# A change to a kernel

A Trainium2 kernel in Tile. Each change is traced through the code before it is run; then its result is given, and at the end why.

## The inputs

From the reference program:

~~~python
D_MODEL = 2048
BATCH = 1
SEQ = 256
DEPTH = 1
MIX_WIDTH = D_MODEL
DIFF_WIDTH = MIX_WIDTH // 2
MLA_WIDTH = MIX_WIDTH - DIFF_WIDTH
DH_DIFF = 64
DV_DIFF = 2 * DH_DIFF
H_DIFF = DIFF_WIDTH // DV_DIFF
QK_NOPE = 128
QK_ROPE = 64
QK_HEAD = QK_NOPE + QK_ROPE
V_MLA = 128
H_MLA = MLA_WIDTH // V_MLA
Q_LORA = 512
KV_LORA = 256
ROPE_THETA = 10000.0
D_FF = ((8 * D_MODEL + 3 * 256 - 1) // (3 * 256)) * 256
REL_BUCKETS = 32
REL_MAX_DIST = 128
Q_BLOCK = 128
EPS = 1e-6
Q_DIFF_COLS = H_DIFF * 2 * DH_DIFF
K_DIFF_COLS = H_DIFF * 2 * DH_DIFF
V_DIFF_COLS = H_DIFF * DV_DIFF
IN_COLS = Q_DIFF_COLS + K_DIFF_COLS + V_DIFF_COLS + Q_LORA + KV_LORA + QK_ROPE
CONV_WIDTH = D_MODEL // 2
CONV_K = 3
HEAD_DIM = 128
ATTN_WIDTH = D_MODEL // 2
N_HEADS = ATTN_WIDTH // HEAD_DIM
D_FF_2 = 4 * D_MODEL
BLOCK_Q = 128
SPLIT_SIZES = (CONV_WIDTH, CONV_WIDTH, CONV_WIDTH,
               ATTN_WIDTH, ATTN_WIDTH, ATTN_WIDTH,
               N_HEADS, D_MODEL, D_MODEL)
def setup_inputs(seed=0):
    out = dict(first_inputs(seed))
    for name, value in second_inputs(seed + 1).items():
        if name != "x":
            out[name + "_2"] = value
    return out
def setup_inputs(seed=0):
    import zlib
    import numpy as np
    out = dict(_drawn_inputs(seed))
    spreads = {}
    factors = {'g_norm1': 8.0,
     'g_q_diff': 8.0,
     'g_k_diff': 8.0,
     'lambda_vecs': 8.0,
     'g_subln': 8.0,
     'g_q_a': 8.0,
     'g_kv_a': 8.0,
     'g_q_mla': 8.0,
     'g_k_mla': 8.0,
     'g_norm2': 6.931,
     'g_mix_2': 3.077,
     'b_gate_2': 8.0,
     'g_mlp_2': 15.387,
     'g_final_2': 7.314,
     'b_f_2': 4.275}
    for name, (base, spread) in spreads.items():
        noise = np.random.default_rng([zlib.crc32(name.encode()), seed]).standard_normal(out[name].shape)
        drawn = base * np.exp(spread * noise) if base else spread * noise
        out[name] = __import__('jax').numpy.asarray(drawn.astype(out[name].dtype))
    for name, factor in factors.items():
        out[name] = (out[name] * factor).astype(out[name].dtype)
    return out
~~~

## The kernel

This version passes the check below. Parts that the changes do not touch are left out, as marked.

~~~python
import math
from collections import deque
from contextlib import ExitStack
import numpy as np
import concourse.bass as bass
import concourse.tile as tile
from concourse import mybir
F32 = mybir.dt.float32
F32R = mybir.dt.float32r
AF = mybir.ActivationFunctionType
ALU = mybir.AluOpType
AX = mybir.AxisListType
P = 128
S = 256
D = 2048
EPS = 1e-6
H = 8
LAMBDA_INIT = 0.8 - 0.6 * math.exp(-0.3 * 0)
# ... lines 19 to 28 stand in the diff
    cst[:, C_ID:C_ID + P] = np.eye(P)
    cst[:, C_TRI:C_TRI + P] = i[:, None] <= i[None, :]
    cst[:, C_ONE:C_ONE + P] = 1.0
    cst[:, C_CAUS:C_CAUS + P] = np.where(i[None, :] <= i[:, None], 0.0, -1e30)
    pos = np.arange(S, dtype=np.float32)
    inv = (np.float32(1.0) / np.float32(10000.0) ** (np.arange(0, 64, 2, dtype=np.float32) / np.float32(64)))
    ang = (pos[:, None] * inv.astype(np.float32)[None, :]).astype(np.float32)
# ... lines 36 to 47 left out
class Buffers:
    def __init__(self, pool, shape, n, name, dtype=F32):
        self.pool, self.shape, self.name, self.dtype = pool, shape, name, dtype
        self.q, self.at, self.low, self.count, self.closing = deque(range(n)), {}, n, 0, None
    def get(self, dtype=None):
        assert self.q, f"out of {self.name}"
        i = self.q.popleft()
        self.low = min(self.low, len(self.q))
        self.count += 1
        if not isinstance(i, int):
            self.at[id(i)] = i, i
            return i
        t = self.pool.tile(self.shape, dtype or self.dtype, name=f"{self.name}{i}_{self.count}", tag=f"{self.name}{i}")
        self.at[id(t)] = i, t
        return t
    def put(self, t):
        i = self.at.pop(id(t))[0]
        if self.closing and not isinstance(i, int):
            self.check()
        else:
            self.q.append(i)
    def lend(self, views):
        self.q.extend(views)
    def retire(self, then):
        self.q = deque(i for i in self.q if isinstance(i, int))
        self.closing = then
        self.check()
    def check(self):
        if self.closing and all(isinstance(i, int) for i, _ in self.at.values()):
            self.closing()
            self.closing = None
class Banks:
    def __init__(self, banks, name):
        self.q, self.name, self.low = deque(banks), name, len(banks)
    def get(self):
        assert self.q, f"out of {self.name}"
        v = self.q.popleft()
        self.low = min(self.low, len(self.q))
        return v
    def put(self, v):
        self.q.append(v)
class Task:
# ... lines 90 to 97 left out
    def drain(self):
        while not self.done:
            self.step()
class Chunk:
    def __init__(self, w, row, nkt, col, n, lhs, done, need=None, after=None):
        self.w, self.row, self.nkt, self.col, self.n = w, row, nkt, col, n
# ... lines 104 to 110 stand in the diff
        m = per(i)
        out += o[:m]
        o = o[m:]
        out.append(w)
    return out + o
class Kernel:
    def __init__(self, tc, I, out, ctx):
        self.tc, self.nc, self.I, self.out = tc, tc.nc, I, out
        pool = ctx.enter_context(tc.tile_pool(name="sb", bufs=1))
        psum = ctx.enter_context(tc.tile_pool(name="ps", bufs=1, space=bass.MemoryType.PSUM))
        dram = ctx.enter_context(tc.tile_pool(name="dr", bufs=1, space=bass.MemoryType.DRAM))
        self.pool, self.dram = pool, dram
# ... lines 123 to 129 stand in the diff
        self.tp = Banks(banks[4:6], "transpose banks")
        self.att = Banks(banks[6:8], "attention banks")
        self.cst = pool.tile([P, N_CST], F32, name="cst")
        self.ident = self.cst[:, C_ID:C_ID + P]
        self.ones = self.cst[:, C_ONE:C_ONE + P]
# ... lines 135 to 142 stand in the diff
        return self.pool.tile([P, n], F32, name=name or f"sm{self.small_n}")
    def task(self, gen):
        t = Task(gen)
        self.side.append(t)
        return t
    def tick(self):
        for t in list(self.side):
            t.step()
        self.side = [t for t in self.side if not t.done]
    def drain(self, *tasks):
        for t in tasks:
            t.drain()
    def mm(self, out, lhsT, rhs, start=True, stop=True):
        self.nc.tensor.matmul(out, lhsT, rhs, start=start, stop=stop)
    def tr(self, out, in_):
        n = in_.shape[0]
        self.nc.tensor.transpose(out, in_, self.cst[:n, C_ID:C_ID + n])
    def rsqrt(self, out, ss, n, scale=None):
        nc = self.nc
        w = out.shape[-1]
        k = 1.0 if scale is None else 1.0 / scale ** 2
        nc.vector.tensor_scalar(out, ss, k / n, k * EPS, op0=ALU.mult, op1=ALU.add)
        nc.gpsimd.tensor_tensor(out, out, self.mhalf[:, :w], op=ALU.pow)
    @staticmethod
    def actv(slot):
        return slot.rearrange("p (h k t) -> p h k t", h=2, k=4)
# ... lines 169 to 337 stand in the diff
        nc = self.nc
        if sec in (2, 5):
# ... lines 340 to 345 stand in the diff
            nc.vector.tensor_tensor(self.gt(k0 // 4), ps, bb, op=ALU.add)
            self.nats.put(bb)
        else:
            for j in range(nkt):
                self.mm(ps[:, j:j + 1], acc[:, j * P:(j + 1) * P], self.ones[:, 0:1])
            b = self.colB[:, 16 * sec + k0:16 * sec + k0 + nkt]
            dst = self.mod[:, sec, k0:k0 + nkt]
            nc.vector.tensor_tensor(dst, ps[:, :nkt], b, op=ALU.add)
            if sec in (1, 4):
                gr = R_G1 if sec == 1 else R_G2
                nc.vector.scalar_tensor_tensor(dst, dst, 1.0, self.colA[:, gr + k0:gr + k0 + nkt],
# ... lines 357 to 362 stand in the diff
        nc = self.nc
        v = self.actv(slot)
        if scale is None:
            a, b = kts[0], kts[-1] + 1
            src = ps[:, :(b - a) * P].rearrange("p (k t) -> p k t", t=P)
            nc.scalar.copy(v[:, 0, a:b], src)
            nc.vector.tensor_tensor(v[:, 1, a:b], src, v[:, 0, a:b].bitcast(F32), op=ALU.subtract)
            return
        for i, kt in enumerate(kts):
            src = ps[:, i * P:(i + 1) * P]
            nc.scalar.activation(v[:, 0, kt], src, AF.Copy, scale=scale(kt))
            nc.vector.scalar_tensor_tensor(v[:, 1, kt], src, scale(kt), v[:, 0, kt].bitcast(F32),
                                           op0=ALU.mult, op1=ALU.subtract)
    def tr4(self, nat):
        ps = self.tp.get()
        for j in range(4):
            self.tr(ps[:, j * P:(j + 1) * P], nat[:, j * P:(j + 1) * P])
        return ps
    def nat_to_T(self, nat, slot, delay=1):
        for _ in range(delay):
            yield
        ps = self.tr4(nat)
        self.put_T(slot, ps)
        self.tp.put(ps)
    def sq_sum(self, src, out):
        j = self.nats.get()
        self.nc.scalar.activation(j[:, :src.shape[-1]], src, AF.Square, accum_out=out)
        self.nats.put(j)
    def norm(self, t, hT, gain=None, mod=None, prep=None):
        nc = self.nc
        ss, r = self.nss[:, t:t + 1], self.nr[:, t:t + 1]
        nc.vector.tensor_reduce(ss, self.ssp[:, t, :], axis=AX.X, op=ALU.add)
        self.rsqrt(r, ss, D)
        yield
        pend = []
        for c in range(5):
            if c < 4:
                xn = self.nats.get()
                xs = self.x[:, t, c * 512:(c + 1) * 512]
                if gain is not None:
# ... lines 403 to 405 left out
                pend.append(xn)
            if c > 0:
# ... lines 408 to 410 left out
                if mod is None:
                    self.put_T(slot, ps)
                else:
                    a, sh = mod
                    for j in range(4):
                        kt = 4 * (c - 1) + j
                        src, dst = ps[:, j * P:(j + 1) * P], xn[:, j * P:(j + 1) * P]
                        if j % 2:
                            nc.scalar.activation(dst, src, AF.Identity, scale=a[:, kt:kt + 1], bias=sh[:, kt:kt + 1])
                        else:
                            nc.vector.tensor_scalar(dst, src, a[:, kt:kt + 1], sh[:, kt:kt + 1], op0=ALU.mult, op1=ALU.add)
                    self.put_T(slot, xn)
                self.tp.put(ps)
                self.nats.put(xn)
            yield
    def start(self):
# ... lines 427 to 458 stand in the diff
        self.nss, self.nr = self.small(2, "nss"), self.small(2, "nr")
# ... lines 460 to 487 stand in the diff
        for t in range(2):
            for c in range(4):
# ... lines 490 to 496 stand in the diff
                xn = self.nats.get()
                nc.scalar.activation(xn, self.x[:, t, c * 512:(c + 1) * 512], AF.Copy, scale=self.nr[:, t:t + 1])
                ps = self.tr4(xn)
                nc.vector.tensor_copy(dst[:, :, t], ps.rearrange("p (k s) -> p k s", s=P))
                self.tp.put(ps)
                self.nats.put(xn)
            yield
    def tables(self):
        nc, I = self.nc, self.I
        hot, rel, flip = self.nats.get(), self.small(H, "rel"), self.nats.get()
        nc.gpsimd.dma_start(hot[:32, :], I["hot"])
        nc.gpsimd.dma_start(rel[:32], I["rel_bias"])
        nc.gpsimd.dma_start(flip[:, :256], I["flip"])
        gtail, lvs = flip[:, 256:384], self.nats.get()
        nc.gpsimd.dma_start(gtail[:, 0:64], I["g_q_mla"][0:1, P:192].broadcast_to([P, 64]))
# ... lines 512 to 519 stand in the diff
        self.att.put(ps)
        vec = self.dram.tile([H, 512], F32, name="vec")
        nc.gpsimd.dma_start(vec, hot[:H, :])
# ... lines 523 to 527 left out
        e2 = self.small(2, "e2")
        nc.vector.tensor_reduce(e2, pr.rearrange("p (a b) -> p a b", b=64), axis=AX.X, op=ALU.add)
        nc.scalar.activation(e2, e2, AF.Exp)
        nc.vector.scalar_tensor_tensor(self.lam, e2[:, 0:1], LAMBDA_INIT, e2[:, 1:2], op0=ALU.add, op1=ALU.subtract)
        self.nats.put(lvs)
        yield
        for t in range(2):
            cos, sin = flip[:, P + t * 64:P + t * 64 + 32], flip[:, P + t * 64 + 32:P + t * 64 + 64]
            for a in range(2):
                g1, g2 = gtail[:, a * 64:a * 64 + 32], gtail[:, a * 64 + 32:a * 64 + 64]
                nc.gpsimd.tensor_tensor(self.cg[:, a, t, 0:32], g1, cos, op=ALU.mult)
                nc.gpsimd.tensor_tensor(self.cg[:, a, t, 32:64], g2, cos, op=ALU.mult)
                nc.vector.scalar_tensor_tensor(self.sg[:, a, t, 0:32], g2, -1.0, sin, op0=ALU.mult, op1=ALU.mult)
                nc.gpsimd.tensor_tensor(self.sg[:, a, t, 32:64], g1, sin, op=ALU.mult)
        self.t5 = [self.slots.get() for _ in range(4)]
        hk = {}
        for h in range(H + 2):
# ... lines 545 to 547 left out
            if h > 1:
                g = h - 2
                ps = self.att.get()
                self.mm(ps[:, :384], flip[:, :P], hk[g][:, :384])
                nc.scalar.copy(self.t5[g // 2][:, (g % 2) * 384:(g % 2) * 384 + 384], ps[:, :384])
                self.att.put(ps)
                self.nats.put(hk[g])
            yield
        self.nats.put(flip)
    def t5_bias(self, h, t):
        o = (h % 2) * 384 + (P if t == 0 else 0)
# ... lines 559 to 565 stand in the diff
            self.h1[g] = [self.slots.get(F32R), self.slots.get(F32R)]
        for a in range(o, o + nkt, 2):
            h32 = self.nats.get()
            hv = h32.rearrange("p (k t s) -> p k t s", k=2, t=2)
            for j in range(2):
                kt = 4 * g + a + j
                nc.vector.tensor_scalar(h32[:, j * S:(j + 1) * S], src[:, a + j], self.mod[:, 1, kt:kt + 1],
                                        self.mod[:, 0, kt:kt + 1], op0=ALU.mult, op1=ALU.add)
            for t in range(2):
                v = self.actv(self.h1[g][t])
                nc.scalar.copy(v[:, 0, a:a + 2], hv[:, :, t])
                nc.vector.tensor_tensor(v[:, 1, a:a + 2], hv[:, :, t], v[:, 0, a:a + 2].bitcast(F32), op=ALU.subtract)
            self.nats.put(h32)
        if o + nkt == 4:
            self.slots.put(self.xnT[g])
    def phase_b(self):
        nc = self.nc
# ... lines 583 to 595 stand in the diff
                dst = self.proj[name][:, t * 512:t * 512 + n]
                if k0 == 0:
                    nc.scalar.copy(dst, ps)
                else:
                    nc.vector.tensor_tensor(dst, ps, dst, op=ALU.add)
                if k0 + nkt == 16:
                    self.proj_done(name, t)
            def after():
                if name == order[-1] and (k0 + nkt) % 4 == 0:
                    for s in self.h1[k0 // 4]:
                        self.slots.put(s)
            def lhs(t, kt):
# ... lines 608 to 614 stand in the diff
        elif t == 1 and name[0] in "qk":
            self.qk_tasks[name] = self.task(self.qk_norm(name))
        elif t == 1:
            self.v_done.add(name)
    def latent(self, name, t):
        nc = self.nc
        n, g, nk = (512, R_GQA, 4) if name == "cq" else (256, R_GKVA, 2)
        src = self.proj[name][:, t * 512:t * 512 + n]
        ss = self.lat[:, (0 if name == "cq" else 2) + t:(0 if name == "cq" else 2) + t + 1]
        self.sq_sum(src, ss)
        self.rsqrt(ss, ss, n)
        if name == "ckv":
            pe = self.proj[name][:, t * 512 + 256:t * 512 + 320]
# ... lines 628 to 632 left out
            nc.gpsimd.tensor_tensor(kp, kp, tmp[:, 0:64], op=ALU.add)
            self.nats.put(tmp)
        yield
        xn = self.nats.get()
        nc.scalar.activation(xn[:, :n], src, AF.Copy, scale=ss)
        yield
        ps = self.tp.get()
        for j in range(nk):
            self.tr(ps[:, j * P:(j + 1) * P], xn[:, j * P:(j + 1) * P])
        if name == "cq":
            slot = self.cqT[t] = self.slots.get(F32R)
            self.put_T(slot, ps, lambda kt: self.colA[:, g + kt:g + kt + 1])
        else:
            if t == 0:
                self.ckvT = self.slots.get(F32R)
            self.put_T(self.ckvT, ps, lambda kt: self.colA[:, g + kt % 2:g + kt % 2 + 1], kts=range(2 * t, 2 * t + 2))
        self.tp.put(ps)
        self.nats.put(xn)
        if t == 1:
            self.slots.put(self.proj[name])
    def qk_norm(self, name):
# ... lines 654 to 656 left out
        for t in range(2):
            src = self.proj[name][:, t * 512:(t + 1) * 512]
            sq = self.nats.get()
            nc.gpsimd.tensor_tensor(sq, src, src, op=ALU.mult)
            nc.vector.tensor_reduce(ss[:, t * 8:t * 8 + 8], sq.rearrange("p (a b) -> p a b", b=64), axis=AX.X, op=ALU.add)
            self.nats.put(sq)
        self.rsqrt(ss, ss, 64, scale=0.125 if name[0] == "q" else None)
        yield
        yield
        if name[0] == "k":
            for t in range(2):
                src = self.proj[name][:, t * 512:(t + 1) * 512].rearrange("p (a b) -> p a b", b=64)
                nc.vector.tensor_tensor(src, src, ss[:, t * 8:t * 8 + 8].unsqueeze(2).broadcast_to([P, 8, 64]), op=ALU.mult)
    def pipe(self, items, every=1):
        live, k, nxt = [], 0, 0
        while nxt < len(items) or live:
            if nxt < len(items) and items[nxt][2](items[nxt][3]) and len(self.nats.q) >= 3:
                live.append((k, items[nxt], {}))
# ... lines 675 to 685 left out
        ps = self.tp.get()
        for i, src in enumerate(pairs):
# ... lines 688 to 690 left out
        ps = self.tp.get()
# ... lines 692 to 696 left out
        ps = self.att.get()
# ... lines 698 to 701 left out
        ps = self.tp.get()
# ... lines 703 to 867 left out
    def phase_c(self):
        nc, I = self.nc, self.I
# ... lines 870 to 887 left out
        def need(t):
            self.drain(*self.latent_tasks)
# ... lines 890 to 909 left out
        c1 = []
        for pr in range(4):
            c1 += mk_q(pr).raws() + mk_kv(pr).raws()
        def mk_o(half, n):
            src = [self.aT, self.bT][half]
            def lhs(t, kt):
                v = self.actv(src[t, kt // 4])
                return v[:, 0, kt % 4], v[:, 1, kt % 4]
# ... lines 918 to 923 left out
            def need(t):
                if half:
                    self.drain(self.attention)
# ... lines 927 to 929 left out
        c2 = [r for n in range(4) for r in mk_o(0, n).raws()]
        c3 = [r for n in range(4) for r in mk_o(1, n).raws()]
# ... lines 932 to 944 left out
    def run_attention(self):
        items = [(h, t) for h in range(H) for t in range(2)]
# ... lines 947 to 954 left out
        return self.task(self.pipe([(d, range(9), d_ready, it) for it in items]
                                   + [(m, range(6), m_ready, it) for it in items]))
    def hT_lhs(self, hT):
        def lhs(t, kt):
            v = self.actv(hT[t, kt // 4])
            return v[:, 0, kt % 4], v[:, 1, kt % 4]
# ... lines 961 to 964 left out
    def ffn(self, hT, need, up, ups, d_ff, w_down, gate, last_after):
# ... lines 966 to 975 left out
        def downs(cs, last):
            def lhs(t, kt):
                v = self.actv(uT[t, cs[0] + kt // 4])
                return v[:, 0, kt % 4], v[:, 1, kt % 4]
            def need_u(t):
                self.drain(*[self.utask[t, c] for c in cs])
# ... lines 982 to 996 left out
        items = []
# ... lines 998 to 1003 left out
    def ffn1(self, hT, need):
        nc, I = self.nc, self.I
        lhs = self.hT_lhs(hT)
# ... lines 1007 to 1024 left out
    def ffn2(self, hT, need):
        nc, I = self.nc, self.I
        lhs = self.hT_lhs(hT)
# ... lines 1028 to 1038 left out
    def mixer(self, hT, need):
        nc, I = self.nc, self.I
        W = I["w_in_2"]
        lhs = self.hT_lhs(hT)
# ... lines 1043 to 1047 left out
        items = []
        def qk_chunk(i):
            nm = ("q", "k")[i // 2] + str(i % 2)
# ... lines 1051 to 1055 left out
        def v_chunk(i):
            def done(t, ps):
                a = i * 344
                while a < (i + 1) * 344:
                    b = min((i + 1) * 344, (a // 512 + 1) * 512)
                    src = ps[:, a - i * 344:b - i * 344]
                    if a < 1024:
                        nm = f"v{a // 512}"
# ... lines 1064 to 1079 left out
        for j in range(2):
# ... lines 1081 to 1094 left out
            def cb_after(st=st, j=j):
                st["task"].drain()
# ... lines 1097 to 1110 left out
        for n in range(4):
# ... lines 1112 to 1137 left out
            def co_need(t):
                self.drain(*self.conv_tasks)
# ... lines 1140 to 1149 left out
            def ao_need(t):
                self.fox.drain()
# ... lines 1152 to 1163 left out
        def m_lhs(t, kt):
            if kt % 4 == 0:
                self.mT_tasks[t, kt // 4].drain()
# ... lines 1167 to 1222 left out
        ps = self.att.get()
# ... lines 1224 to 1231 left out
    def fox_stages(self):
# ... lines 1233 to 1238 left out
        def s0(it, st):
# ... lines 1240 to 1245 left out
            self.tp.put(ps)
            ps = self.att.get()
            self.mm(ps[:, :S], self.lf[:, 0, h:h + 1].broadcast_to([P, P]), tri1, stop=False)
            self.mm(ps[:, P:S], self.lf[:, 1, h:h + 1].broadcast_to([P, P]), self.tri, start=False)
            dd = self.nats.get()
            caus = self.cst[:, C_CAUS:C_CAUS + P]
            nc.vector.tensor_scalar(dd[:, P:S], ps[:, :P], -1.0, self.cnat[:, 1, h:h + 1], op0=ALU.mult, op1=ALU.add)
            for t in range(2):
                nc.vector.scalar_tensor_tensor(dd[:, 2 * t * P:2 * t * P + P], caus, self.cnat[:, t, h:h + 1],
                                               ps[:, t * P:t * P + P], op0=ALU.add, op1=ALU.subtract)
            self.att.put(ps)
            self.dqk[h] = (qk, dd)
        def s1(it, st):
# ... lines 1259 to 1261 left out
            ps = self.att.get()
            self.mm(ps[:, :n], qk[:, t * P:(t + 1) * P], qk[:, S:S + n])
            L = dd[:, 0:P] if t == 0 else dd[:, P:P + S]
            nc.vector.scalar_tensor_tensor(L, ps[:, :n], P ** -0.5, L, op0=ALU.mult, op1=ALU.add)
            self.att.put(ps)
# ... lines 1267 to 1277 left out
        def s4(it, st):
# ... lines 1279 to 1282 left out
            self.att.put(ps)
            if t and h % 4 == 3:
                for nm in "qkv":
                    self.slots.put(qkv[f"{nm}{h // 4}"])
# ... lines 1287 to 1292 left out
    def final_norm(self, t, gains):
        nc = self.nc
        ss, r = self.nss[:, t:t + 1], self.nr[:, t:t + 1]
        nc.vector.tensor_reduce(ss, self.ssp[:, t, :], axis=AX.X, op=ALU.add)
# ... lines 1297 to 1301 left out
        yield
    def load_gain(self, name):
        s = [self.slots.get(), self.slots.get()]
        src = self.I[name]
        for i in range(2):
            self.row_bcast(s[i], src, i * 1024, 1024)
# ... lines 1308 to 1319 stand in the diff
        c1, c2, c3 = self.phase_c()
# ... lines 1321 to 1329 stand in the diff
            norms[2, t].drain()
        def need3(t):
            norms[3, t].drain()
        def need4(t):
# ... lines 1334 to 1340 stand in the diff
            self.add(its)
        self.pos = 0
        self.pump()
        self.run(b_items[0])
        self.run(b_items[1])
        self.t5_task = self.task(self.tables())
        for its in b_items[2:-1]:
            self.run(its)
# ... lines 1349 to 1360 stand in the diff
        self.free_gt()
# ... lines 1362 to 1386 stand in the diff
    def on_last(self, items, f):
        ch = [it for it in items if it[0] == "w"][-1][1]
        old = ch.done
# ... lines 1390 to 1392 left out
        ch.done = done
# ... lines 1394 to 1401 left out
_INS = ["x", "c", "rel_bias", "w_ada", "b_ada", "g_norm1", "w_in", "g_q_diff", "g_k_diff", "lambda_vecs", "g_subln",
        "g_q_a", "w_q_b", "g_kv_a", "w_kv_b", "g_q_mla", "g_k_mla", "w_out", "g_norm2", "w_gate", "w_up", "w_down",
        "g_mix_2", "w_in_2", "b_f_2", "b_gate_2", "conv_w_2", "w_conv_out_2", "w_attn_out_2", "w_mix_out_2",
        "g_mlp_2", "w_ff1_2", "w_ff2_2", "g_final_2"]
def kernel(**inputs):
# ... lines 1407 to 1413 left out
    data = {name: _np.ascontiguousarray(inputs[name]) for name in _INS}
    data.update(shape_constants())
    for name, a in data.items():
        if name in _LAYERED:
            a = a.reshape(a.shape[1:])
        elif a.ndim == 1:
            a = a.reshape(1, -1)
        arrays[f"in_{name}_dram"] = a
        args[name] = nc.dram_tensor(f"in_{name}_dram", a.shape, _mybir.dt.from_np(a.dtype), kind="ExternalInput").ap()
    out = nc.dram_tensor("out_0_dram", (1, S, D), F32, kind="ExternalOutput").ap()
# ... lines 1424 to 1427 left out
~~~

## The check

Each version is built for the chip and then run in the instruction-level simulator with its race detector on. The run must end, and the outputs must be finite and agree with the reference within bounds. A version can fail by a data race, a semaphore race, a deadlock, NaN or inf, wrong values, a read of memory that it has not written, or a refusal by the build. The simulator fills memory that was never written with NaN and refuses most reads of bytes that still belong to an earlier tile. Tile gives a tile its slot at its first write; tiles of one tag take their slots in the order in which the code first writes them, while other ready work may be reordered; a deadlock over slots is found when the kernel is built.

## Change 1, to the kernel above

~~~diff
--- before.py
+++ after.py
@@ -19,10 +19,11 @@
 D_FF = 5632
 D_FF2 = 8192
 C_ID, C_TRI, C_ONE, C_CAUS, N_CST = 0, 128, 256, 384, 512
-R_C, R_G1, R_G2, R_GQA, R_GKVA, R_CONV, R_GQD, R_GKD, R_GSUB, R_GQM, R_GKM, N_ROWS = (
-    0, 16, 32, 48, 52, 54, 78, 79, 80, 81, 82, 83)
+R_G2, R_GQA, R_GKVA, R_CONV, R_GQD, R_GKD, R_GSUB, R_GQM, R_GKM, N_ROWS = (
+    0, 16, 20, 22, 46, 47, 48, 49, 50, 51)
+R_G1 = 64
 KG = [(0, 2), (2, 2), (4, 4), (8, 4), (12, 4)]
-N_SLOT, N_NAT, N_RING = 20, 7, 11
+N_SLOT, N_NAT, N_RAW, N_UNIT = 20, 7, 8, 7
 def shape_constants():
     cst = np.zeros((P, N_CST), np.float32)
     i = np.arange(P)
@@ -104,7 +105,7 @@
         self.lhs, self.done, self.need, self.after = lhs, done, need, after
         self.ps = [None, None]
     def raws(self):
-        return [("w", self, k, min(4, self.nkt - k)) for k in range(0, self.nkt, 4)]
+        return [("w", self, k) for k in range(0, self.nkt, 2)]
 def weave(ws, others, per):
     out, o = [], list(others)
     for i, w in enumerate(ws):
@@ -123,7 +124,8 @@
         self.x = pool.tile([P, 2, D], F32, name="x_res")
         self.slots = Buffers(pool, [P, 1024], N_SLOT, "slot")
         self.nats = Buffers(pool, [P, 512], N_NAT, "nat")
-        self.ring = Buffers(pool, [P, 2048], N_RING, "ring")
+        self.rawb = Buffers(pool, [P, 1024], N_RAW, "raw")
+        self.unitb = Buffers(pool, [P, 2048], N_UNIT, "unit", F32R)
         banks = [psum.tile([P, 512], F32, name=f"bank{i}") for i in range(8)]
         self.acc = Banks(banks[:3], "acc")
         self.adab = Banks(banks[3:4], "ada bank")
@@ -135,8 +137,8 @@
         self.tri = self.cst[:, C_TRI:C_TRI + P]
         self.side = []
         self.items, self.passed = [], deque()
-        self.n_dma = self.n_split = self.raws_live = self.units_live = 0
-        self.R, self.NB, self.early = 6, 4, False
+        self.n_dma = self.n_split = self.units_live = self.n_units = self.n_done = 0
+        self.NB, self.lead = 4, 1
         self.small_n = 0
     def small(self, n, name=None):
         self.small_n += 1
@@ -169,169 +171,129 @@
     def row_bcast(self, dst, ap2d, col, n):
         self.nc.gpsimd.dma_start(dst, ap2d[0:1, col:col + n].broadcast_to([P, n]))
     def add(self, items):
-        for it in items:
-            idx = len(self.items)
-            d = {"kind": it[0], "it": it, "buf": None, "units": [], "split": 0}
-            self.items.append(d)
-            if it[0] == "w":
-                _, ch, k, nk = it
-                for o in range(0, nk, 2):
-                    u = {"item": d, "off": o, "nk": min(2, nk - o), "ch": ch, "kt": k + o, "buf": None}
-                    d["units"].append(u)
-        return items
+        self.items += [{"it": it, "kind": it[0], "raw": None, "buf": None} for it in items]
     def pump(self):
         nc = self.nc
         while True:
             moved = False
-            while self.raws_live < self.R and self.n_dma < len(self.items) and self.ring.q:
+            while self.n_dma < len(self.items) and self.rawb.q:
                 d = self.items[self.n_dma]
-                d["buf"] = self.ring.get()
-                raw = d["buf"]
+                d["rawb"] = self.rawb.get()
                 if d["kind"] == "w":
-                    _, ch, k, nk = d["it"]
-                    w, row, col, n = ch.w, ch.row + k * P, ch.col, ch.n
+                    _, ch, k = d["it"]
+                    w, row, col, n, nk = ch.w, ch.row + k * P, ch.col, ch.n, 2
                 else:
                     _, sec, k0, nkt, r = d["it"]
-                    n = nkt * P
-                    nk = 2048 // n
+                    n, nk = nkt * P, 8 // nkt
                     w, row, col = self.I["w_ada"], r * nk * P, sec * D + k0 * P
-                d["raw"] = raw[:, :nk * n].rearrange("p (k n) -> p k n", n=n)
+                d["raw"] = d["rawb"][:, :nk * n].rearrange("p (k n) -> p k n", n=n)
                 nc.sync.dma_start(d["raw"], w[row:row + nk * P, col:col + n].rearrange("(k p) n -> p k n", p=P))
                 self.n_dma += 1
-                self.raws_live += 1
                 moved = True
-            while self.n_split < len(self.items):
+            while self.n_split < self.n_dma:
                 d = self.items[self.n_split]
-                if d["buf"] is None:
+                if d["kind"] == "a":
+                    self.passed.append((self.n_units, d))
+                elif self.units_live >= self.NB or not self.unitb.q:
                     break
-                if d["kind"] == "a":
-                    self.passed.append(d)
-                    if self.early:
-                        self.use_passed()
-                    self.n_split += 1
-                    moved = True
-                    continue
-                if self.units_live >= self.NB or not self.ring.q:
-                    break
-                u = d["units"][d["split"]]
-                d["split"] += 1
-                n, nk = u["ch"].n, u["nk"]
-                u["buf"] = self.ring.get(F32R)
-                v = u["buf"][:, :2 * nk * n].rearrange("p (h k n) -> p h k n", h=2, n=n)
-                u["v"] = v
-                src = d["raw"][:, u["off"]:u["off"] + nk]
-                nc.scalar.copy(v[:, 0], src)
-                nc.vector.tensor_tensor(v[:, 1], src, v[:, 0].bitcast(F32), op=ALU.subtract)
-                self.units_live += 1
-                if u is d["units"][-1]:
-                    self.n_split += 1
-                    self.ring.put(d["buf"])
-                    self.raws_live -= 1
+                else:
+                    n = d["it"][1].n
+                    d["buf"] = self.unitb.get()
+                    v = d["v"] = d["buf"][:, :4 * n].rearrange("p (h k n) -> p h k n", h=2, n=n)
+                    nc.scalar.copy(v[:, 0], d["raw"])
+                    nc.vector.tensor_tensor(v[:, 1], d["raw"], v[:, 0].bitcast(F32), op=ALU.subtract)
+                    self.units_live += 1
+                    self.n_units += 1
+                    self.rawb.put(d["rawb"])
+                self.n_split += 1
                 moved = True
             if not moved:
                 return
     def use_passed(self):
-        while self.passed:
-            self.ada_item(self.passed.popleft())
-    def unit_mm(self, u, t):
-        ch = u["ch"]
-        if u["kt"] == 0:
+        while self.passed and self.passed[0][0] <= self.n_done + self.lead:
+            self.ada_item(self.passed.popleft()[1])
+    def unit_mm(self, d, t):
+        _, ch, k = d["it"]
+        if k == 0:
             if ch.need:
                 ch.need(t)
             ch.ps[t] = self.acc.get()
         ps = ch.ps[t][:, :ch.n]
-        v = u["v"]
-        for i in range(u["nk"]):
-            kt = u["kt"] + i
-            hi, lo = ch.lhs(t, kt)
-            self.mm(ps, hi, v[:, 0, i], start=kt == 0, stop=False)
+        v = d["v"]
+        for i in range(2):
+            hi, lo = ch.lhs(t, k + i)
+            self.mm(ps, hi, v[:, 0, i], start=k + i == 0, stop=False)
             self.mm(ps, hi, v[:, 1, i], start=False, stop=False)
-            self.mm(ps, lo, v[:, 0, i], start=False, stop=kt == ch.nkt - 1)
-        if u["kt"] + u["nk"] == ch.nkt:
+            self.mm(ps, lo, v[:, 0, i], start=False, stop=k + i == ch.nkt - 1)
+        if k + 2 == ch.nkt:
             ch.done(t, ps)
             self.acc.put(ch.ps[t])
             if t == 1 and ch.after:
                 ch.after()
+        if t == 1:
+            self.unitb.put(d["buf"])
+            self.units_live -= 1
+            self.n_done += 1
+    def between(self):
+        self.pump()
+        self.use_passed()
+        self.pump()
+        self.tick()
     def run(self, items, head=0, tail=0):
-        steps = []
-        first = None
-        for it in items:
-            d = self.items[self.pos]
-            assert d["it"] is it
-            self.pos += 1
-            if d["kind"] == "a":
-                steps.append(("a", d))
-            else:
-                steps += [("u", u) for u in d["units"]]
-        n = len(steps)
-        blocks = []
-        i = 0
+        steps = self.items[self.pos:self.pos + len(items)]
+        assert all(d["it"] is it for d, it in zip(steps, items))
+        self.pos += len(items)
+        i, n = 0, len(steps)
         while i < n:
-            if i < head:
-                j = min(head, n)
-            elif i >= n - tail:
-                j = n
-            else:
-                j = i + 1
-            blocks.append(steps[i:j])
-            i = j
-        for b in blocks:
+            j = min(head, n) if i < head else n if i >= n - tail else i + 1
+            us = [d for d in steps[i:j] if d["kind"] == "w"]
             self.pump()
-            us = [s for s in b if s[0] == "u"]
             if len(us) > 1:
                 for t in range(2):
-                    for _, u in us:
-                        assert u["buf"] is not None
-                        self.unit_mm(u, t)
-                        if t == 1:
-                            self.release(u)
-                        self.pump()
-                        self.tick()
+                    for d in us:
+                        self.unit_mm(d, t)
+                        self.between()
             else:
-                for _, u in us:
-                    self.unit_mm(u, 0)
-                    self.unit_mm(u, 1)
-                    self.release(u)
-                    self.pump()
-                    self.tick()
-            for k, d in b:
-                if k == "a":
-                    while d in self.passed:
-                        self.ada_item(self.passed.popleft())
-                    self.pump()
-                    self.tick()
-    def release(self, u):
-        self.ring.put(u["buf"])
-        self.units_live -= 1
+                for d in us:
+                    self.unit_mm(d, 0)
+                    self.unit_mm(d, 1)
+                self.between()
+            i = j
+        self.use_passed()
     def ada_item(self, d):
         _, sec, k0, nkt, r = d["it"]
         nc = self.nc
-        raw, n = d["raw"], nkt * P
-        nk = 2048 // n
+        n, nk = nkt * P, 8 // nkt
+        kts = [(r * nk + j, d["raw"][:, j]) for j in range(nk)]
         last = (r + 1) * nk == 16
         if sec == 5:
             if r == 0:
                 self.gacc = self.nats.get()
             acc = self.gacc
-            for j in range(nk):
-                c = self.cpad[:, nk * r + j, 0:1]
-                if r == 0 and j == 0:
-                    nc.vector.tensor_scalar(acc, raw[:, j], c, None, op0=ALU.mult)
+            for kt, w in kts:
+                c = self.cpad[:, kt, 0:1]
+                if kt == 0:
+                    nc.vector.tensor_scalar(acc, w, c, None, op0=ALU.mult)
                 else:
-                    nc.vector.scalar_tensor_tensor(acc, raw[:, j], c, acc, op0=ALU.mult, op1=ALU.add)
+                    nc.vector.scalar_tensor_tensor(acc, w, c, acc, op0=ALU.mult, op1=ALU.add)
+            self.rawb.put(d["rawb"])
         else:
-            if r == 0:
+            self.ada_wait.append(d)
+            self.ada_kts += kts
+            if len(self.ada_kts) < 4:
+                return
+            if self.ada_kts[0][0] == 0:
                 self.aps = self.adab.get()
-            for j in range(nk):
-                kt = nk * r + j
-                q = 32 * (j % 4)
-                self.mm(self.aps[q:q + 32, :n], self.cpad[:, kt, :], raw[:, j], start=kt < 4, stop=kt >= 12)
+            for kt, w in self.ada_kts:
+                q = 32 * (kt % 4)
+                self.mm(self.aps[q:q + 32, :n], self.cpad[:, kt, :], w, start=kt < 4, stop=kt >= 12)
+            for e in self.ada_wait:
+                self.rawb.put(e["rawb"])
+            self.ada_wait, self.ada_kts = [], []
             if last:
                 acc = self.nats.get()
                 nc.scalar.copy(acc[:, :n], self.aps[:, :n])
                 self.adab.put(self.aps)
-        self.ring.put(d["buf"])
-        self.raws_live -= 1
         if last:
             self.ada_tasks[sec, k0] = self.task(self.ada_end(sec, k0, nkt, acc))
     def ada_end(self, sec, k0, nkt, acc):
@@ -340,6 +302,7 @@
             bb = self.nats.get()
             self.row_bcast(bb, self.I["b_ada"], sec * D + k0 * P, 512)
         yield
+        self.col_task.drain()
         ps = self.att.get()
         if sec in (2, 5):
             self.mm(ps, self.ones, acc)
@@ -357,6 +320,8 @@
                                                op0=ALU.add, op1=ALU.mult)
         self.att.put(ps)
         self.nats.put(acc)
+        if sec == 0:
+            self.make_h(k0, nkt)
     def gt(self, n):
         return self.gts[n // 2][:, (n % 2) * 512:(n % 2) * 512 + 512]
     def put_T(self, slot, ps, scale=None, kts=range(4), joint=True):
@@ -427,32 +392,36 @@
         nc, I = self.nc, self.I
         self.mhalf = self.small(32, "mhalf")
         self.cpad = self.pool.tile([P, 16, 32], F32, name="cpad")
-        rowA, rowB = self.nats.get(), self.nats.get()
-        nc.scalar.dma_start(rowA[0:16, :P], I["c"].rearrange("o (r p) -> (o r) p", p=P))
+        rowB = self.nats.get()
+        def rows(dma, t, r, name):
+            src = I[name]
+            while len(src.shape) > 2:
+                src = src.rearrange("a b c -> (a b) c")
+            src = src.rearrange("o (r p) -> (o r) p", p=P)
+            dma(t[r:r + src.shape[0], :P], src)
+        rows(nc.scalar.dma_start, rowB, 0, "c")
         nc.sync.dma_start(self.cst, I["cst"])
         for t in range(2):
             nc.sync.dma_start(self.x[:, t], I["x"][0, t * P:(t + 1) * P, :])
         nc.vector.memset(self.cpad, 0.0)
         nc.vector.memset(self.mhalf, -0.5)
-        def rows(r, name):
-            src = I[name]
-            while len(src.shape) > 2:
-                src = src.rearrange("a b c -> (a b) c")
-            src = src.rearrange("o (r p) -> (o r) p", p=P)
-            nc.gpsimd.dma_start(rowA[r:r + src.shape[0], :P], src)
-        rows(R_G1, "g_norm1")
-        nc.gpsimd.dma_start(rowB[0:96, :P], I["b_ada"].rearrange("o (r p) -> (o r) p", p=P))
-        rows(R_G2, "g_norm2")
-        rows(R_GQA, "g_q_a")
-        rows(R_GKVA, "g_kv_a")
-        rows(R_CONV, "conv_w_2")
-        rows(R_GSUB, "g_subln")
+        rowC = self.nats.get()
+        rows(nc.scalar.dma_start, rowC, 96, "g_norm1")
+        nc.scalar.dma_start(rowC[0:96, :P], I["b_ada"].rearrange("o (r p) -> (o r) p", p=P))
+        rowA = self.nats.get()
+        dma = nc.gpsimd.dma_start
+        rows(dma, rowA, R_G2, "g_norm2")
+        rows(dma, rowA, R_GQA, "g_q_a")
+        rows(dma, rowA, R_GKVA, "g_kv_a")
+        rows(dma, rowA, R_CONV, "conv_w_2")
+        rows(dma, rowA, R_GSUB, "g_subln")
         for c in range(2):
-            nc.gpsimd.dma_start(rowA[R_GQD:R_GQD + 1, c * 64:c * 64 + 64], I["g_q_diff"])
-            nc.gpsimd.dma_start(rowA[R_GKD:R_GKD + 1, c * 64:c * 64 + 64], I["g_k_diff"])
-        nc.gpsimd.dma_start(rowA[R_GQM:R_GQM + 1, :P], I["g_q_mla"][:, 0:P])
-        nc.gpsimd.dma_start(rowA[R_GKM:R_GKM + 1, :P], I["g_k_mla"][:, 0:P])
-        self.colA, self.colB = self.small(N_ROWS, "colA"), self.small(96, "colB")
+            dma(rowA[R_GQD:R_GQD + 1, c * 64:c * 64 + 64], I["g_q_diff"])
+            dma(rowA[R_GKD:R_GKD + 1, c * 64:c * 64 + 64], I["g_k_diff"])
+        dma(rowA[R_GQM:R_GQM + 1, :P], I["g_q_mla"][:, 0:P])
+        dma(rowA[R_GKM:R_GKM + 1, :P], I["g_k_mla"][:, 0:P])
+        self.colA = self.small(R_G1 + 16, "colA")
+        self.colB = self.small(96, "colB")
         self.gqk, self.gsub = self.small(2, "gqk"), self.small(1, "gsub")
         self.mod = self.pool.tile([P, 5, 16], F32, name="mod")
         self.ssp = self.pool.tile([P, 2, 4], F32, name="ssp")
@@ -460,28 +429,35 @@
         self.bf, self.lam = self.small(H, "bf"), self.small(1, "lam")
         self.cg = self.pool.tile([P, 2, 2, 64], F32, name="cg")
         self.sg = self.pool.tile([P, 2, 2, 64], F32, name="sg")
-        self.ada_tasks = {}
+        self.ada_tasks, self.ada_wait, self.ada_kts = {}, [], []
         ps = self.tp.get()
-        self.tr(ps[:, :16], rowA[:16, :P])
+        self.tr(ps[:, :16], rowB[:16, :P])
         nc.scalar.activation(self.cpad[:, :, 0], ps[:, :16], AF.Silu)
         self.tp.put(ps)
+        self.nats.put(rowB)
+        self.rowA = rowA
+        self.col_task = self.task(self.mod_columns(rowC))
         self.x_task = self.task(self.x_norm())
-        self.col_task = self.task(self.columns(rowA, rowB))
-    def columns(self, rowA, rowB):
-        nc = self.nc
-        yield
+    def columns(self):
+        nc = self.nc
         ps = self.tp.get()
-        self.tr(ps[:, :N_ROWS], rowA[:N_ROWS, :P])
-        self.tr(ps[:, P:P + 96], rowB[:96, :P])
-        nc.vector.tensor_copy(self.colA, ps[:, :N_ROWS])
-        nc.vector.tensor_copy(self.colB, ps[:, P:P + 96])
+        self.tr(ps[:, :N_ROWS], self.rowA[:N_ROWS, :P])
+        A = self.colA
+        nc.vector.tensor_copy(A[:, :N_ROWS], ps[:, :N_ROWS])
         self.tp.put(ps)
-        self.nats.put(rowA)
-        self.nats.put(rowB)
-        A = self.colA
+        self.nats.put(self.rowA)
         nc.vector.tensor_tensor(self.gqk[:, 0:1], A[:, R_GQD:R_GQD + 1], A[:, R_GKD:R_GKD + 1], op=ALU.mult)
         nc.vector.tensor_tensor(self.gqk[:, 1:2], A[:, R_GQM:R_GQM + 1], A[:, R_GKM:R_GKM + 1], op=ALU.mult)
         nc.vector.tensor_scalar(self.gsub, A[:, R_GSUB:R_GSUB + 1], 1.0 - LAMBDA_INIT, None, op0=ALU.mult)
+    def mod_columns(self, rowC):
+        nc = self.nc
+        yield
+        ps = self.tp.get()
+        self.tr(ps[:, :112], rowC[:112, :P])
+        nc.vector.tensor_copy(self.colB, ps[:, :96])
+        nc.vector.tensor_copy(self.colA[:, R_G1:R_G1 + 16], ps[:, 96:112])
+        self.tp.put(ps)
+        self.nats.put(rowC)
     def x_norm(self):
         nc = self.nc
         self.xnT = [self.slots.get() for _ in range(4)]
@@ -490,7 +466,8 @@
                 self.sq_sum(self.x[:, t, c * 512:(c + 1) * 512], self.ssp[:, t, c:c + 1])
             nc.vector.tensor_reduce(self.nss[:, t:t + 1], self.ssp[:, t, :], axis=AX.X, op=ALU.add)
             self.rsqrt(self.nr[:, t:t + 1], self.nss[:, t:t + 1], D)
-        yield
+        for _ in range(3):
+            yield
         for c in range(4):
             dst = self.xnT[c].rearrange("p (k t s) -> p k t s", k=4, t=2)
             for t in range(2):
@@ -512,8 +489,10 @@
         nc.gpsimd.dma_start(gtail[:, 64:128], I["g_k_mla"][0:1, P:192].broadcast_to([P, 64]))
         nc.gpsimd.dma_start(lvs[:, :256], I["lambda_vecs"].rearrange("o a b -> o (a b)").broadcast_to([P, 256]))
         nc.gpsimd.dma_start(self.bf, I["b_f_2"].broadcast_to([P, H]))
-        for _ in range(2):
+        for _ in range(6):
             yield
+        self.columns()
+        yield
         ps = self.att.get()
         self.mm(ps[:H, :], rel[:32, :H], hot[:32, :])
         nc.scalar.copy(hot[:H, :], ps[:H, :])
@@ -559,7 +538,7 @@
         return self.t5[h // 2][:, o:o + S]
     def make_h(self, k0, nkt):
         nc = self.nc
-        self.drain(self.x_task, self.col_task, self.ada_tasks[0, k0], self.ada_tasks[1, k0])
+        self.drain(self.x_task, self.ada_tasks[1, k0])
         g, o = k0 // 4, k0 % 4
         src = self.xnT[g].rearrange("p (k s) -> p k s", k=4)
         if o == 0:
@@ -583,13 +562,11 @@
         cols = {"q0": (0, 512), "q1": (512, 512), "k0": (1024, 512), "k1": (1536, 512), "v0": (2048, 512),
                 "v1": (2560, 512), "cq": (3072, 512), "ckv": (3584, 320)}
         order = ["cq", "ckv", "k0", "q0", "v0", "k1", "q1", "v1"]
-        self.proj, self.h1, made = {}, {}, set()
+        self.proj, self.h1 = {}, {}
         def mk(k0, nkt, name):
             col, n = cols[name]
             def need(t):
-                if k0 not in made:
-                    made.add(k0)
-                    self.make_h(k0, nkt)
+                self.ada_tasks[0, k0].drain()
             def done(t, ps):
                 if name not in self.proj:
                     self.proj[name] = self.slots.get()
@@ -608,7 +585,7 @@
                 v = self.actv(self.h1[k0 // 4][t])
                 return v[:, 0, k0 % 4 + kt], v[:, 1, k0 % 4 + kt]
             return Chunk(self.I["w_in"], k0 * P, nkt, col, n, lhs, done, need, after)
-        return [[mk(k0, nkt, nm).raws()[0] for nm in order] for k0, nkt in KG]
+        return [[r for nm in order for r in mk(k0, nkt, nm).raws()] for k0, nkt in KG]
     def proj_done(self, name, t):
         if name in ("cq", "ckv"):
             self.latent_tasks.append(self.task(self.latent(name, t)))
@@ -1308,12 +1285,12 @@
         return s, (lambda c: s[c // 2][:, (c % 2) * 512:(c % 2) * 512 + 512])
     def build(self):
         L = 6
-        held = [self.ring.get() for _ in range(2)]
-        self.nats.lend([r[:, i * 512:(i + 1) * 512] for r in held for i in range(4)])
-        self.R, self.NB = 5, 4
+        held = [self.unitb.get(F32) for _ in range(3)]
+        self.nats.lend([r[:, i * 512:(i + 1) * 512] for r in held[:2] for i in range(4)])
+        self.rawb.lend([held[2][:, i * 1024:(i + 1) * 1024] for i in range(2)])
         self.start()
         def ada(sec, k0, nkt):
-            return [("a", sec, k0, nkt, r) for r in range(nkt)]
+            return [("a", sec, k0, nkt, r) for r in range(2 * nkt)]
         def pair(a, b, g):
             return ada(a, 4 * g, 4) + ada(b, 4 * g, 4)
         gb = self.phase_b()
@@ -1321,9 +1298,9 @@
         mods = [ada(1, k0, nkt) + ada(0, k0, nkt) for k0, nkt in KG] + [ada(2, 0, 4) + ada(2, 4, 4)]
         b_items = [mods[0]] + [weave(w, m, lambda i: 1) for w, m in zip(gb, mods[1:])]
         rest = ada(2, 8, 4) + ada(2, 12, 4) + [i for g in range(4) for i in pair(4, 3, g)]
-        c1_items = weave(c1, rest[:16], lambda i: 2)
-        c2_items = weave(c2, rest[16:32], lambda i: 2)
-        c3_items = weave(c3, rest[32:], lambda i: 2)
+        c1_items = weave(c1, rest[:32], lambda i: 3)
+        c2_items = weave(c2, rest[32:64], lambda i: 2)
+        c3_items = weave(c3, rest[64:], lambda i: 2)
         h2, h3, h4 = {}, {}, {}
         norms = {}
         def need2(t):
@@ -1334,7 +1311,7 @@
             norms[4, t].drain()
         f1, sizes = self.ffn1(h2, need2)
         g2 = [i for g in range(4) for i in ada(5, 4 * g, 4)]
-        f1_items = weave(f1, g2, lambda i: 1 if i > 5 and i % 2 else 0)
+        f1_items = weave(f1, g2, lambda i: 1 if i > 11 and i % 2 else 0)
         z_items, mix_items = self.mixer(h3, need3)
         f2_items, _ = self.ffn2(h4, need4)
         for its in b_items + [c1_items, c2_items, c3_items, f1_items, z_items, mix_items, f2_items]:
@@ -1349,12 +1326,11 @@
         self.gts = [self.slots.get(), self.slots.get()]
         self.attention = self.run_attention()
         self.run(b_items[-1])
-        self.early = True
-        self.use_passed()
         self.run(c1_items)
         self.run(c2_items)
-        self.nats.retire(lambda: [self.ring.put(r) for r in held])
-        self.R, self.NB = 3, 7
+        self.nats.retire(lambda: [self.unitb.put(r) for r in held[:2]])
+        self.rawb.retire(lambda: self.unitb.put(held[2]))
+        self.NB = 7
         self.on_last(c3_items, lambda t: norms.__setitem__((2, t), self.task(self.norm(t, h2, mod=(self.mod[:, 4], self.mod[:, 3])))))
         self.run(c3_items, 0, L)
         self.acc.put(self.adab.get())
@@ -1362,25 +1338,25 @@
         self.gts = [self.slots.get(), self.slots.get()]
         gm = {}
         self.on_last(f1_items, lambda t: norms.__setitem__((3, t), self.task(self.norm(t, h3, gain=gm["f"]))))
-        n_last = len(f1_items) - 8
+        n_last = len(f1_items) - 16
         self.run(f1_items[:n_last], L, 0)
         gm["s"], gm["f"] = self.load_gain("g_mix_2")
         self.run(f1_items[n_last:], 0, L)
-        self.run(z_items[:8], L, 0)
+        self.run(z_items[:16], L, 0)
         self.free_slots(gm["s"])
-        self.run(z_items[8:])
+        self.run(z_items[16:])
         gm["s"], gm["f"] = self.load_gain("g_mlp_2")
         self.on_last(mix_items, lambda t: norms.__setitem__((4, t), self.task(self.norm(t, h4, gain=gm["f"]))))
         self.run(mix_items, 0, L)
-        self.run(f2_items[:8], L, 0)
+        self.run(f2_items[:16], L, 0)
         self.free_slots(gm["s"])
-        n_last = len(f2_items) - 8
-        self.run(f2_items[8:n_last])
+        n_last = len(f2_items) - 16
+        self.run(f2_items[16:n_last])
         gs, gf = self.load_gain("g_final_2")
         self.on_last(f2_items, lambda t: norms.__setitem__((5, t), self.task(self.final_norm(t, gf))))
         self.run(f2_items[n_last:], 0, L)
         self.drain(norms[5, 0], norms[5, 1])
-        self.lows = {q.name: q.low for q in (self.slots, self.nats, self.ring, self.acc, self.tp, self.att)}
+        self.lows = {q.name: q.low for q in (self.slots, self.nats, self.rawb, self.unitb, self.acc, self.tp, self.att)}
     def free_slots(self, s):
         for v in s:
             self.slots.put(v)
~~~

### Trace

1. Hunks in order.
- Constants: row indices renumbered, R_G1 = 64, ring count replaced by N_RAW 8 and N_UNIT 7.
- `raws`: one item per 2 k-tiles.
- Init: `ring` becomes `rawb` [P,1024] and `unitb` [P,2048]; new counters.
- `add`, `pump`, `use_passed`, `unit_mm`, `between`, `run`: the stream rewritten, with passed items gated by `n_done + lead`.
- `ada_item`: half-size raws, gathered into four k-tiles in `ada_kts`.
- `ada_end`: drains `col_task`; section 0 calls `make_h`.
- `start`, `columns`, `mod_columns`, `x_norm`, `tables`: rowA, rowB and rowC split; `columns` runs inside `tables`.
- `make_h`, `phase_b`: the drain moves; all raws are listed.
- `build`: three held units, item counts doubled, two retires.

2. Space. Old ring: 11 × 8192 = 90112 bytes per partition. New: 8 × 4096 + 7 × 8192 = 32768 + 57344 = 90112. colA goes from 83 to 80 columns. No growth.

3. Row indices. R_G2 holds 0-15, R_GQA 16-19, R_GKVA 20-21, R_CONV 22-45 (3 × 1024 / 128 = 24 rows), then single rows 46 to 50; N_ROWS = 51. Is every transposed row written? rowA rows 0-50 come from the five `rows` calls, the two 64-column halves of rows 46 and 47, and rows 49 and 50. rowC has b_ada in 0-95 and g_norm1 in 96-111, and the transpose takes 112. rowB takes c in 0-15. colA columns 51-63 stay unwritten; the indices in use never reach them, since R_G1 covers 64-79.

4. Is colA read before it is written? The first reader is section 1 in `ada_end`, at R_G1, and `self.col_task.drain()` stands before it, so `mod_columns` has been emitted. R_GQA is read by `latent`, started from `proj_done` at `k0 + nkt == 16`, in b_items[5]. `columns()` runs on about the seventh step of `t5_task`, which is created before b_items[2]; that list alone has 8 + 16 = 24 steps, each ticking. R_G2 is read by section 4, later still. Tile then orders the accesses.

5. Nested drains: `ada_end` for section 0 drains x_task and section 1 from inside a tick. Those tasks stand earlier in `side`, and none drains the caller, so no generator re-enters itself. `make_h` runs after `mod[:,0]` is written and after the section 1 task is drained.

6. Does `ada_tasks[0, k0]` exist at `need`? b_items[0] is ada(1,0,2) + ada(0,0,2), 8 items with n_units 0. Ten raws are available (8 + 2 lent), so the first pump passes all 8 and `use_passed` consumes them. mods[1] has 8 items over 8 units. mods[2] has 16 items over 8 units, so 8 trail; each trailing step runs `between`, with n_units equal to n_done, and `run` ends with `use_passed`. mods[3] and mods[4] have 16 over 16. All exist in time.

7. Can a unit lack `v` when `unit_mm` takes it? Passed items before unit m have count ≤ m = n_done, so they are consumed; ones that stay held come behind unit n_done+1, which is already split. `ada_wait` keeps at most one raw between calls. In the middle of b_items[3], at most four units are live against 7 − 3 = 4 buffers, and unit m is always the oldest. No starvation of raws appears.

8. The tail and head blocks need 6 units live at once, as t = 0 passes over all of them before any put. Before the retires only 4 buffers exist. In c3 (16 units), `need` drains `self.attention` on the first unit, returning its lent nats; `ada_end` accumulators last one or two ticks. `rawb` views return as their raws are split or consumed. The closings give back 3 buffers, making 7 with NB = 7, before the last six units. Does f1's head block hold an "a" item? The weave starts at i = 13, beyond head 6. The block is all weights.

9. Slots with the earlier `make_h`. In b_items[2]: xnT 3, h1[0] 2, proj 8, t5 4 = 17. The section 0 items for k0 = 4 trail the units, but with lead 1 they are used before the last unit, so h1[1] makes 19 before h1[0] is back, then 18, then 16. In b_items[3]: 18 at the peak, of 20. Before b_items[5]: h1 2, proj 8, t5 4, gts 2 = 16, plus cqT and ckvT 3 = 19. The asserts hold.

10. ada arithmetic. nkt = 2: nk = 4, n = 256, one item gives four k-tiles. nkt = 4: nk = 2, n = 512, two items. Over r = 0..7 the last has (7+1)·2 = 16. The matmul quarters are q = 32·(kt % 4), start at kt < 4, stop at kt ≥ 12. Each quadrant holds one group; the Trainium skill's PSUM page says groups in different quadrants of one bank are independent. The raws are put after the matmuls that read them, and `adab` goes back at the last item.

11. Unit arithmetic: `start=k + i == 0`, `stop=k + i == nkt - 1`, done at `k + 2 == nkt`. Visible k-tile counts are even: 2 and 4 in KG, 4 for w_q_b, 2 for w_kv_b, 8 for each w_out half, 16 for D. The buffer returns on t = 1 after its matmuls, so a tag's next tile always follows the last use in the code. That removes a slot cycle.

12. Weaves. c1 has 4 × (2 + 1) = 12 units, 3 each = 36 ≥ 32. c2 has 16 units, 2 each = 32. c3 has 16 left, used by the eighth unit, so `self.acc.put(self.adab.get())` finds the bank returned. f1 spreads 32 items over units 13 to 75, where the old spread was raws 7 to 37 (units 14 to 74). The old code took passed items as soon as loaded, the new one with lead 1, so section 5 can finish a few units later; the down-projection's gate lines are left out, so this cannot be closed further.

13. Lent views: `lend` pushes raw views of held[2], `get` registers them by id, `put` pops the same id; after `retire` a returned view calls `check`, which puts held[2], registered in `unitb` by `get(F32)`. The three callbacks pair correctly.

14. Weighing. Nothing printed leads to a failure. The riskiest new access is the six-unit block reading `d["v"]`, closed by the attention drain in `need` before c3's tail; the later arrival of section 5 remains as residue. The forecast is a pass.

Verdict before the run: it passes the check (chance of passing: 80 in 100).

### Result

The version passed the check.

## Why change 1 passed

A near version read memory that it had not written, or went out of bounds:

~~~text
RuntimeError: Attempt to read data for sbuf tensor colB_103 (id: 17) accessed memory that's uninitialized
~~~

From that version to this one:

~~~diff
--- before.py
+++ after.py
@@ -303,4 +303,5 @@
             self.row_bcast(bb, self.I["b_ada"], sec * D + k0 * P, 512)
         yield
+        self.col_task.drain()
         ps = self.att.get()
         if sec in (2, 5):
@@ -436,5 +437,6 @@
         self.nats.put(rowB)
         self.rowA = rowA
-        self.x_task = self.task(self.x_norm(rowC))
+        self.col_task = self.task(self.mod_columns(rowC))
+        self.x_task = self.task(self.x_norm())
     def columns(self):
         nc = self.nc
@@ -448,5 +450,14 @@
         nc.vector.tensor_tensor(self.gqk[:, 1:2], A[:, R_GQM:R_GQM + 1], A[:, R_GKM:R_GKM + 1], op=ALU.mult)
         nc.vector.tensor_scalar(self.gsub, A[:, R_GSUB:R_GSUB + 1], 1.0 - LAMBDA_INIT, None, op0=ALU.mult)
-    def x_norm(self, rowC):
+    def mod_columns(self, rowC):
+        nc = self.nc
+        yield
+        ps = self.tp.get()
+        self.tr(ps[:, :112], rowC[:112, :P])
+        nc.vector.tensor_copy(self.colB, ps[:, :96])
+        nc.vector.tensor_copy(self.colA[:, R_G1:R_G1 + 16], ps[:, 96:112])
+        self.tp.put(ps)
+        self.nats.put(rowC)
+    def x_norm(self):
         nc = self.nc
         self.xnT = [self.slots.get() for _ in range(4)]
@@ -458,11 +469,4 @@
         for _ in range(3):
             yield
-        ps = self.tp.get()
-        self.tr(ps[:, :112], rowC[:112, :P])
-        nc.vector.tensor_copy(self.colB, ps[:, :96])
-        nc.vector.tensor_copy(self.colA[:, R_G1:R_G1 + 16], ps[:, 96:112])
-        self.tp.put(ps)
-        self.nats.put(rowC)
-        yield
         for c in range(4):
             dst = self.xnT[c].rearrange("p (k t s) -> p k t s", k=4, t=2)
~~~

The easiest place to break is the first read of `self.colB` in `ada_end`: `b = self.colB[:, 16 * sec + k0:...]`. The build emits instructions in the order in which the Python generators are stepped, so the write of `colB` must be emitted before that read. This rule comes from the code; the message confirms what follows when it is broken.

In the near version the write stood inside `x_norm`, after `for _ in range(3): yield`, so after its norm section it needed further steps. `ada_end` yields only once. All 8 items of `mods[0]` are passed by the `pump` before `run` and consumed by `use_passed` in the first `between`, so both `ada_end` tasks take their first step in the same tick as `x_norm`. One tick later section 1 reads `colB`, while `x_norm` is still yielding. The message names `colB_103` as uninitialized; it names no reader, so section 1 is likely. Section 0's drain of `x_task` sits in `make_h`, after its own read, so it could not help.

Here `mod_columns` is a task of its own with one `yield`, created before any `ada_end`, and `self.col_task.drain()` stands ahead of the read. The kernel before the change was protected by the order alone, with no drain in `ada_end`: `columns` yielded once and its task was already in `side`. R_G1 columns of `colA` have the same writer and the same closing line.

On a chip. No chip run of this version is shown, and a pass in the simulator leaves that open.

The trace in hindsight. The forecast was right, and step 4 decided it: it quotes `self.col_task.drain()` and says that `mod_columns` is emitted before the first reader.

Step 13 is false in "The three callbacks pair correctly": there are two, one given to `nats.retire` and one to `rawb.retire`. Step 6 is not exact in "with n_units equal to n_done": the counter runs ahead by the units that are live, up to four there; what matters is that the count recorded with the trailing items is not above `n_done + lead`.

Step 14 ranks the six-unit block as the riskiest access, but the near run failed at `colB`, which step 4 had closed. The pass settles, for the simulator, the doubt of step 12 about section 5 finishing later, and the slot and nat margins of steps 8 and 9. Step 11's k-tile counts for `w_q_b` and `w_kv_b`, and step 8's point that all lent nats are back, rest partly on left-out lines.

To carry over. When a write is moved into another generator task, count the yields before the write against the yields before each reader, and look for a drain ahead of the first read.
